# A change to a kernel

A Trainium2 kernel in raw Bass. Each change is traced through the code before it is run; then its result is given, and at the end why.

## The inputs

From the reference program:

~~~python
D_MODEL = 1024
BATCH = 1
SEQ = 256
DEPTH = 2
GRID_W = 64
CTX_LEN = 256
N_MOD = 6
HEAD_DIM = 64
N_DIR = 2
RMS_EPS = 1e-6
DN_HEADS = (3 * D_MODEL) // (8 * HEAD_DIM)
DN_HEAD_DIM = HEAD_DIM
DN_WIDTH = DN_HEADS * DN_HEAD_DIM
DN_CONV = 3
DN_CHUNK = 64
SW_Q_HEADS = (3 * D_MODEL) // (8 * HEAD_DIM)
SW_KV_HEADS = SW_Q_HEADS // 3
SW_HEAD_DIM = HEAD_DIM
SW_WIDTH = SW_Q_HEADS * SW_HEAD_DIM
SW_KV_WIDTH = SW_KV_HEADS * SW_HEAD_DIM
SW_WINDOW = 128
SW_BLOCK = 128
ROPE_THETA = 10000.0
NEG_INF = -1e30
HY_CH = D_MODEL - DN_WIDTH - SW_WIDTH
HY_ORDER = 2
HY_CONV = 3
HY_BANDS = 16
HY_EMB = 1 + 2 * HY_BANDS
HY_FFN = 64
HY_FAST_DECAY = 0.3
HY_SLOW_DECAY = 1.5
HY_TARGET = 1e-2
IN_SIZES = (3 * DN_WIDTH, DN_WIDTH, N_DIR * DN_HEADS, N_DIR * DN_HEADS, (HY_ORDER + 1) * HY_CH, SW_WIDTH, SW_KV_WIDTH, SW_KV_WIDTH)
N_IN = sum(IN_SIZES)
DENSE_FF = 256 * ((8 * D_MODEL // 3 + 255) // 256)
N_EXPERTS = 8
TOP_K = 2
EXPERT_FF = 7 * D_MODEL // 2
N_MOE = DEPTH // 2
~~~

The reference program's inputs, by name, type and shape:

~~~text
x: float32 [1, 256, 1024]
c: float32 [1, 1024]
ctx: float32 [1, 256, 1024]
c_ctx: float32 [1024]
w_mod: float32 [2, 1024, 6144]
b_mod: float32 [2, 6144]
norm_mix_g: float32 [2, 1024]
norm_ffn_g: float32 [2, 1024]
w_in: float32 [2, 1024, 2968]
dn_conv_w: float32 [2, 3, 1152]
dn_a_log: float32 [2, 2, 6]
dn_dt_bias: float32 [2, 2, 6]
dn_norm_g: float32 [2, 64]
hy_conv_w: float32 [2, 3, 768]
hy_w1: float32 [2, 33, 64]
hy_b1: float32 [2, 64]
hy_freq1: float32 [2, 64]
hy_w2: float32 [2, 64, 64]
hy_b2: float32 [2, 64]
hy_freq2: float32 [2, 64]
hy_w3: float32 [2, 64, 1024]
hy_b3: float32 [2, 1024]
hy_skip: float32 [2, 2, 256]
sw_sink: float32 [2, 6]
w_out: float32 [2, 1024, 1024]
ffn_w_gate: float32 [1, 1024, 2816]
ffn_w_up: float32 [1, 1024, 2816]
ffn_w_down: float32 [1, 2816, 1024]
moe_router: float32 [1, 1024, 8]
moe_w_gate: float32 [1, 8, 1024, 3584]
moe_w_up: float32 [1, 8, 1024, 3584]
moe_w_down: float32 [1, 8, 3584, 1024]
final_norm_g: float32 [1024]
~~~

## The kernel

This version passes the check below. Parts that the changes do not touch are left out, as marked.

~~~python
from contextlib import ExitStack
import numpy as np
import concourse.bass as bass
from concourse import mybir
P = 128
ALU = mybir.AluOpType
ACT = mybir.ActivationFunctionType
F32 = mybir.dt.float32
U32 = mybir.dt.uint32
X_AXIS = mybir.AxisListType.X
D_MODEL = 1024
SEQ = 256
N_TOK = 2 * SEQ
N_LAYERS = 2
HEAD = 64
# ... lines 16 to 19 left out
N_EXPERTS = 8
FFN_EXPERT = 3584
# ... lines 22 to 28 left out
KT = D_MODEL // P
TT = N_TOK // P
N_MOD_TILES = 6 * KT
PAIRS = DN_HEADS // 2
DIRS = 2
PROBS = DIRS * DN_HEADS
DN_TILES = 3 * PAIRS
HY_TILES = 3 * HY_CH // P
SW_TILES = SW_HEADS // 2
CHUNK = P
LEVELS = 7
C_DN, C_Z, C_A = 0, 1152, 1536
C_HY, C_Q, C_K, C_V = 1560, 2328, 2712, 2840
ABV = 24 + 2 * HEAD
SLOT = 2048
RING = 7
MOD_SLOTS = N_MOD_TILES // 2
IN_SLOTS = 12
# ... lines 47 to 55 stand in the diff
    [0, KT, KT, N_MOD_TILES, 3 * DN_TILES, 3 * HY_TILES, 1, 1, 1, 1, 1]).tolist()
def shape_constants():
    t = np.arange(P)
# ... lines 59 to 70 left out
    half, n = HEAD // 2, HEAD // 4
    inv = np.power(np.float32(10000.0), -np.arange(n, dtype=np.float32) / np.float32(n)).astype(np.float32)
    pos = np.arange(SEQ)
    for ch in range(P):
# ... lines 75 to 79 left out
        first = c % half < n
        k[ch + n if first else ch - n, K_ROT + ch] = -1.0 if first else 1.0
    for qt in range(2):
# ... lines 83 to 89 stand in the diff
    for base, tab in ((H_C, np.cos(ang)), (H_S, np.sin(ang)), (H_CT, np.cos(ang).T / SEQ),
                      (H_ST, -np.sin(ang).T / SEQ)):
# ... lines 92 to 100 left out
    both = np.stack([win, win], axis=1)
    both[0, 1] = 0.0
    h[:, H_WIN:H_WIN + 4 * HY_CH] = both.reshape(2, P, 2 * HY_CH).transpose(1, 0, 2).reshape(P, -1)
    return k, h
def build(nc, a, out):
    with ExitStack() as ctx:
        def sb(name, shape, dt=F32):
            return ctx.enter_context(nc.sbuf_tensor(name, shape, dt))
        def sem(name):
            return ctx.enter_context(nc.semaphore(name))
        ps = [ctx.enter_context(nc.psum_tensor(f"bank{i}", [P, 512], F32)) for i in range(8)]
        ring = sb("ring", [P, RING, SLOT])
        con = sb("con", [P, K_END])
        xT = sb("xT", [P, KT, N_TOK])
        hT = sb("hT", [P, KT, N_TOK])
# ... lines 116 to 119 left out
        cs = sb("cs", [P, KT, 2])
        mod = sb("mod", [P, N_MOD_TILES, 2])
        amul = sb("amul", [P, 2, KT, 2])
        rows = sb("rows", [P, 2 * PROBS + SW_HEADS])
        qkv = sb("qkv", [P, DN_TILES, N_TOK])
        zz = sb("zz", [P, PAIRS, N_TOK])
# ... lines 126 to 129 left out
        def carve(at, *shape):
            n = int(np.prod(shape))
            assert at + n <= WORK, (at, shape)
            v = work[:, at:at + n]
            if len(shape) == 2:
                v = v.rearrange("p (a b) -> p a b", a=shape[0])
            elif len(shape) == 3:
                v = v.rearrange("p (a b c) -> p a b c", a=shape[0], b=shape[1])
            return v, at + n
        SEG = lambda lo: (N_TOK - lo) // SEQ
        hy, at = carve(0, HY_TILES, N_TOK)
        qT, at = carve(at, SW_TILES, N_TOK)
        kT, after_proj = carve(at, N_TOK)
        hc, at = carve(after_proj, H_END)
        w3, at = carve(at, 4 * HY_CH)
        w12, at = carve(at, P)
        kre, at = carve(at, 2, 2 * HY_CH)
        kim, at = carve(at, 2, 2 * HY_CH)
        hy_scratch = at
        kern, at = carve(at, 2, 2, 2 * HY_CH)
        hh1, at = carve(at, SEQ)
        hh2, at = carve(at, SEQ)
        htmp, at = carve(at, SEQ)
# ... lines 153 to 158 stand in the diff
        pim, at = carve(at, 2, N_TOK)
        ptmp, at = carve(at, N_TOK)
        sc, at = carve(after_proj, 2, N_TOK)
        pT, at = carve(at, 2, N_TOK)
        rot, at = carve(at, 4, SEQ)
        st, at = carve(at, 2, 8)
        ktok, at = carve(0, TT, DN_HEADS * HEAD)
        vtok, at = carve(at, TT, DN_HEADS * HEAD)
        gt, at = carve(at, TT, PROBS)
        bt, at = carve(at, TT, PROBS)
        gc, at = carve(at, TT, PROBS)
        eg, at = carve(at, TT, PROBS)
        gtmp, at = carve(at, TT, PROBS)
        gtmp2, at = carve(at, TT, PROBS)
        kds, at = carve(at, PROBS)
        Amat, at = carve(at, PROBS, CHUNK)
        Xm, at = carve(at, PROBS, CHUNK)
        XT, at = carve(at, PROBS, CHUNK)
        Bm, at = carve(at, PROBS, CHUNK)
        QK, at = carve(at, PROBS, CHUNK)
        egb, at = carve(at, 2 * PAIRS, CHUNK)
        kb, at = carve(at, 2 * PAIRS, CHUNK)
        state, at = carve(at, 2 * PAIRS, P)
        kd, at = carve(at, 2 * PAIRS, P)
        rhs, at = carve(at, PROBS, HEAD)
        Am, at = carve(at, PROBS, CHUNK)
        qd, at = carve(at, 2 * PAIRS, CHUNK)
# ... lines 186 to 198 stand in the diff
        ident = con[:, K_ID:K_ID + P]
        ones = con[:, K_ONE:K_ONE + P]
        blk = con[:, K_BLK:K_BLK + P]
# ... lines 202 to 205 left out
        def row_loads(layer):
# ... lines 207 to 209 left out
            flat = lambda v: v.rearrange("a b -> (a b)")
# ... lines 211 to 229 left out
        HY_PHASES = 23
        phase = sem("phase")
# ... lines 232 to 237 stand in the diff
        conv_done = sem("conv_done")
        copy_done = sem("copy_done")
        score_ready, score_read = sem("score_ready"), sem("score_read")
        max_ready, exp_ready, prob_ready = sem("max_ready"), sem("exp_ready"), sem("prob_ready")
        turn_ready, turn_read = sem("turn_ready"), sem("turn_read")
        pv_ready, pv_read = sem("pv_ready"), sem("pv_read")
        am_ready, b_ready, b_copied = sem("am_ready"), sem("b_ready"), sem("b_copied")
        p_ready, x_done = sem("p_ready"), sem("x_done")
# ... lines 246 to 252 stand in the diff
        w_mod_v = a["w_mod"].rearrange("l (k p) n -> l p k n", p=P)
        NS = {"mod": MOD_SLOTS, "in": IN_SLOTS, "out": OUT_SLOTS}
        def wide(s):
            return ring[:, s % RING, :].rearrange("p (k n) -> p k n", k=KT)
        def deep(s):
            return ring[:, s % RING, :].rearrange("p (k n) -> p k n", k=2)
        in_tiles = ([("dn", i) for i in range(DN_TILES)] + [("z", i) for i in range(PAIRS)]
                    + [("hy", i) for i in range(HY_TILES)] + [("q", i) for i in range(SW_TILES)] + [("k", 0)])
        def halves(dst, src):
            return [(dst[:, 0:KT // 2], src[:, 0:KT // 2]), (dst[:, KT // 2:KT], src[:, KT // 2:KT])]
        def in_slot_loads(layer, j, s):
# ... lines 264 to 268 left out
            if pair[0][0] in ("q", "k") or pair[1][0] in ("q", "k"):
                loads = []
# ... lines 271 to 286 left out
        def out_slot_loads(layer, j, s):
# ... lines 288 to 291 left out
            return [(wide(s)[:, 0:5, :], plain), (wide(s)[0:HEAD, 5:8, :], sw[0]), (wide(s)[HEAD:P, 5:8, :], sw[1])]
        def gu_loads(wm, r, s):
            return halves(wide(s), wm[:, r * ROUND_F:(r + 1) * ROUND_F].rearrange("(k p) n -> p k n", p=P))
# ... lines 295 to 300 stand in the diff
            for r in range(1, n):
                yield "g", r
                yield "u", r
                yield "d", r - 1
            yield "d", n - 1
        plan = []
        for layer in range(N_LAYERS):
# ... lines 308 to 316 left out
            if layer == 0:
                for kind, r in round_order(DENSE_ROUNDS):
                    if kind == "d":
                        plan.append((lambda s, r=r: dn_loads(a["ffn_w_down"][0], r, s), (down_ready, KT * (r + 1))))
                    else:
# ... lines 322 to 333 stand in the diff
            n = S_MOE + j
            return counts[n % RING] + MOE_USE * (j // RING + 1)
        block = ctx.enter_context(nc.Block())
        @block.sync
        def _(sp):
            def load(loads, s):
                for dst, src in loads:
                    sp.dma_start(dst, src).then_inc(slot_full[s % RING], 16)
            for s, (loads, _) in enumerate(plan):
                if s == 0:
                    sp.dma_start(con[:, :], a["k_con"]).then_inc(setup_in, 16)
# ... lines 345 to 348 left out
                    sp.dma_start(vrow2[0:KT, :], a["c_ctx"].rearrange("(k p) -> k p", p=P)).then_inc(setup_in, 16)
                    sp.dma_start(vrow2[KT:2 * KT, :], a["c"][0].rearrange("(k p) -> k p", p=P)).then_inc(setup_in, 16)
                    sp.dma_start(vrow2[2 * KT:3 * KT, :],
                                 a["final_norm_g"].rearrange("(k p) -> k p", p=P)).then_inc(setup_in, 16)
                if s >= RING:
# ... lines 354 to 383 stand in the diff
            sp.wait_ge(out_done, 16)
        class Link:
            def __init__(self, eng, chain):
                self.eng, self.chain, self.n, self.phases, self.told = eng, chain, 0, 0, {}
            def __call__(self, ins):
                self.n += 1
                ins.then_inc(self.chain, 1)
                self.eng.wait_ge(self.chain, self.n)
            def end_phase(self):
                self.phases += 1
                self.eng.drain().then_inc(phase, 1)
                self.eng.wait_ge(phase, 4 * self.phases)
# ... lines 396 to 410 left out
        def over(ap, n):
            return ap.unsqueeze(2).to_broadcast([P, ap.shape[1], n])
# ... lines 413 to 418 stand in the diff
            mine = ("z", "q", "k")
            per = [sum(k not in mine for k in kinds), sum(k in mine for k in kinds)]
# ... lines 421 to 425 left out
        def _(pe):
            link = Link(pe, None)
            T = nc.tensor
            s = 0
            def full(s):
                pe.wait_ge(slot_full[s % RING], landed[s])
# ... lines 432 to 667 left out
            def gate_up(R, ft, sg, lo, first):
                if not first:
                    pe.wait_ge(act_ready, 2 * R + ft - 1)
                for which in range(2):
                    for k in range(KT):
                        last = T.matmul(ps[2 * ft + which][:, lo:N_TOK], wide(sg + which)[:, k, ft * P:(ft + 1) * P],
                                        hT[:, k, lo:N_TOK], start=(k == 0), stop=(k == KT - 1))
                last.then_inc(gu_ready, 1)
            def down(R, par, sd, lo, first):
                pe.wait_ge(act_ready, 2 * R + 2)
                for d in range(KT):
                    if not (first and d < 4):
                        pe.wait_ge(down_added, KT * R + d - 3)
                    for ft in range(2):
                        last = T.matmul(ps[4 + d % 4][:, lo:N_TOK], deep(sd)[:, ft, d * P:(d + 1) * P],
                                        act[:, par, ft, lo:N_TOK], start=(ft == 0), stop=(ft == 1))
                    last.then_inc(down_ready, 1)
            for layer in range(N_LAYERS):
                last_layer = layer == N_LAYERS - 1
                lo = SEQ if last_layer else 0
                pe.wait_ge(rows_in, ROW_LOADS * 16 * (layer + 1))
# ... lines 689 to 701 stand in the diff
                for j in range(IN_SLOTS):
                    full(s)
                    for half in range(2):
# ... lines 705 to 707 left out
                        if j == 0:
                            for tt in range(2):
                                for k in range(KT):
                                    last = T.matmul(ps[half][:, tt * ABV:(tt + 1) * ABV],
                                                    hT[:, k, (2 * half + tt) * P:(2 * half + tt + 1) * P],
                                                    wide(s)[:, k, 0:ABV], start=(k == 0), stop=(k == KT - 1))
                        else:
# ... lines 715 to 718 left out
                            for k in range(KT):
                                last = T.matmul(ps[n % 4][:, t0:N_TOK], wide(s)[:, k, half * P:(half + 1) * P],
                                                hT[:, k, t0:N_TOK], start=(k == 0), stop=(k == KT - 1))
                        last.then_inc(proj_ready, 1)
# ... lines 723 to 727 left out
                for j in range(OUT_SLOTS):
                    full(s)
                    for half in range(2):
# ... lines 731 to 733 left out
                        for k in range(KT):
                            last = T.matmul(ps[n % 4][:, lo:N_TOK], wide(s)[:, k, half * P:(half + 1) * P],
                                            hT[:, k, lo:N_TOK], start=(k == 0), stop=(k == KT - 1))
                        last.then_inc(mix_ready, 1)
# ... lines 738 to 755 left out
                else:
                    pe.wait_ge(router_in, 16)
                    for t in range(2):
# ... lines 759 to 792 stand in the diff
                for t in range(2):
                    T.transpose(ps[k][:, t * P:(t + 1) * P], hT[:, k, SEQ + t * P:SEQ + (t + 1) * P], ident)
# ... lines 795 to 797 left out
        def _(ac):
            link = Link(ac, act_chain)
            A = nc.scalar
# ... lines 801 to 808 left out
            def modulated(which, lo, base):
                for k in range(KT):
                    ac.wait_ge(normed, base + k + 1)
# ... lines 812 to 876 left out
            def delta(layer, lo):
# ... lines 878 to 897 left out
                for i in range(4):
# ... lines 899 to 912 left out
                    for lv in range(1, LEVELS):
                        for g, d, qs in GROUPS:
# ... lines 915 to 919 left out
                            ac.wait_ge(b_copied, ix + 1)
# ... lines 921 to 938 left out
            def silus(R, ft, lo, first):
                ac.wait_ge(gu_ready, 2 * R + ft + 1)
                if not first:
                    ac.wait_ge(act_ready, 2 * R + ft - 1)
                A.activation(sil[:, ft, lo:N_TOK], ps[2 * ft][:, lo:N_TOK], ACT.Silu).then_inc(sil_ready, 1)
            n_normed = 0
# ... lines 945 to 950 stand in the diff
                modulated(0, 0, n_normed)
                n_normed += KT
                kinds = ["abv"] * 2 + [k for k, _ in in_tiles]
                for n in range(2, len(kinds)):
                    kind, i = in_tiles[n - 2]
                    if kind == "hy":
                        continue
                    if kind == "dn":
                        who, per, upto = read_before(n)
                        ac.wait_ge(who, layer * per + upto)
                        link(A.activation(qkv[:, i, :], qkv[:, i, :], ACT.Silu))
                        continue
                    ac.wait_ge(proj_ready, layer * len(kinds) + n + 1)
                    _, per, upto = read_before(n)
                    if kind == "z":
                        A.activation(zz[:, i, lo:N_TOK], ps[n % 4][:, lo:N_TOK], ACT.Silu).then_inc(copy_done, 1)
                    elif kind == "q":
                        A.copy(qT[:, i, lo:N_TOK], ps[n % 4][:, lo:N_TOK]).then_inc(copy_done, 1)
                    else:
                        A.copy(kT[:, :], ps[n % 4][:, :]).then_inc(copy_done, 1)
                    ac.wait_ge(copy_done, layer * per + upto)
# ... lines 972 to 979 left out
                if not last_layer:
                    for r in range(DENSE_ROUNDS):
                        for ft in range(2):
                            silus(r, ft, lo, r == 0)
# ... lines 984 to 1001 stand in the diff
                ac.wait_ge(normed, n_normed + k + 1)
                link(A.activation(hT[:, k, SEQ:N_TOK], hT[:, k, SEQ:N_TOK], ACT.Copy,
# ... lines 1004 to 1009 left out
            ac.drain().then_inc(rows_out, 1)
            ended.append(link.phases)
        @block.vector
        def _(ve):
            link = Link(ve, dve_chain)
            V = nc.vector
            def tt(out, a_, b_, op):
                link(V.tensor_tensor(out, a_, b_, op))
# ... lines 1018 to 1155 left out
            def delta(layer, lo):
# ... lines 1157 to 1258 left out
                for j in range(PAIRS):
                    x_ = XT_flat(j)[:, lo:N_TOK]
                    link(V.reciprocal(x_, x_))
                    link(V.scalar_tensor_tensor(out=x_, in0=x_, scalar=vcol[:, V_DNG:V_DNG + 1], in1=zz[:, j, lo:N_TOK],
# ... lines 1263 to 1283 stand in the diff
                    for st_ in range(lo // SEQ, 2):
                        c = slice(st_ * SEQ, (st_ + 1) * SEQ)
                        last = V.scalar_tensor_tensor(out=xT[:, d, c], in0=ps[4 + d % 4][:, c],
                                                      scalar=mod[:, 5 * KT + d, st_:st_ + 1], in1=xT[:, d, c],
                                                      op0=ALU.mult, op1=ALU.add)
                    last.then_inc(down_added, 1)
            n_normed = 0
            for layer in range(N_LAYERS):
                last_layer = layer == N_LAYERS - 1
# ... lines 1293 to 1325 left out
                for n in range(KT):
                    ve.wait_ge(mix_ready, layer * KT + n + 1)
                    for st_ in range(lo // SEQ, 2):
                        c = slice(st_ * SEQ, (st_ + 1) * SEQ)
                        last = V.scalar_tensor_tensor(out=xT[:, n, c], in0=ps[n % 4][:, c],
                                                      scalar=mod[:, 2 * KT + n, st_:st_ + 1], in1=xT[:, n, c],
                                                      op0=ALU.mult, op1=ALU.add)
                    last.then_inc(mix_added, 1)
# ... lines 1334 to 1344 left out
                else:
                    link.end_phase()
                    link(V.tensor_copy(lg[:, :, :], ps[0][:, 0:16].rearrange("p (a b) -> p a b", a=2)))
                    for t in range(2):
                        link(V.max(top[:, t, :], lg[:, t, :]))
                        link(V.max_index(topi[:, t, :], top[:, t, :], lg[:, t, :]))
# ... lines 1351 to 1381 stand in the diff
            for k in range(4, KT):
                for t in range(2):
                    link(V.tensor_copy(hT[:, 2 * t + k // 4, k % 4 * P:(k % 4 + 1) * P], ps[k][:, t * P:(t + 1) * P]))
            ve.drain().then_inc(rows_out, 1)
            ended.append(link.phases)
        @block.gpsimd
        def _(po):
# ... lines 1389 to 1393 left out
            for layer in range(N_LAYERS):
                last_layer = layer == N_LAYERS - 1
                link(G.memset(hh2[HEAD:HEAD + 1, :], 1.0))
                for dst, src in row_loads(layer):
                    po.dma_start(dst, src).then_inc(rows_in, 16)
# ... lines 1399 to 1431 left out
                link.end_phase()
                if last_layer:
# ... lines 1434 to 1440 stand in the diff
            ended.append(link.phases)
        assert len(set(ended)) == 1, ended
# ... lines 1443 to 1461 left out
~~~

## The check

Each version is built for the chip and then run in the instruction-level simulator with its race detector on. The run must end, and the outputs must be finite and agree with the reference within bounds. A version can fail by a data race, a semaphore race, a deadlock, NaN or inf, wrong values, a read of memory that it has not written, or a refusal by the build. The simulator fills memory that was never written with NaN and refuses most reads of bytes that still belong to an earlier tile.

## Change 1, to the kernel above

~~~diff
--- before.py
+++ after.py
@@ -47,9 +47,13 @@
 OUT_SLOTS = KT // 2
 ROUND_F = 2 * P
 DENSE_ROUNDS = FFN_DENSE // ROUND_F
-MOE_ROUNDS = FFN_EXPERT // ROUND_F
+CAP = 128
+EXTRA = 3
+PASSES = N_EXPERTS + EXTRA
+MOE_F = 4 * P
+MOE_ROUNDS = FFN_EXPERT // MOE_F
 (K_ID, K_ONE, K_BLK, K_INC, K_LVL, K_COS, K_SIN, K_ROT, K_BAND, K_IOTA, K_END) = np.cumsum(
-    [0, P, P, P, 2 * P, 2 * LEVELS * P, SEQ, SEQ, P, 2 * N_TOK, 8]).tolist()
+    [0, P, P, P, 2 * P, 2 * LEVELS * P, SEQ, SEQ, P, 2 * N_TOK, P]).tolist()
 (H_C, H_S, H_CT, H_ST, H_WIN, H_FEAT, H_END) = np.cumsum(
     [0, 2 * SEQ, 2 * SEQ, 2 * SEQ, 2 * SEQ, 2 * 2 * HY_CH, SEQ]).tolist()
 (V_GMIX, V_GFFN, V_BMOD, V_DNC, V_HYC, V_DNG, V_FR1, V_B1, V_FR2, V_B2, V_END) = np.cumsum(
@@ -83,7 +87,7 @@
         q = qt * P + t
         far = np.abs(q[:, None] - pos[None]) > SW_WINDOW
         k[:, K_BAND + qt * N_TOK + SEQ:K_BAND + (qt + 1) * N_TOK] = np.where(far, -1e30, 0.0)
-    k[:, K_IOTA:K_IOTA + 8] = np.arange(8)
+    k[:, K_IOTA:K_IOTA + P] = np.arange(P)
     h = np.zeros((P, H_END), np.float32)
     m = np.arange(SEQ)
     ang = np.pi * np.mod(m[:, None] * (2 * m[None] + 1), 4 * SEQ) / (2 * SEQ)
@@ -153,6 +157,7 @@
         htmp2, at = carve(at, SEQ)
         hnorm, at = carve(at, 2 * HY_CH)
         hskip, at = carve(at, 2 * HY_CH)
+        modr, _ = carve(hy_scratch, N_MOD_TILES * P)
         ut, at = carve(hy_scratch, 2, N_TOK)
         x1t, at = carve(at, 2, N_TOK)
         pre, at = carve(at, 2, N_TOK)
@@ -186,13 +191,29 @@
         vnew = kb.rearrange("p a b -> p (a b)").rearrange("p (q d) -> p q d", q=PROBS)
         sil, at = carve(0, 2, N_TOK)
         act, at = carve(at, 2, 2, N_TOK)
-        geb, at = carve(at, N_EXPERTS, SEQ)
+        htok, at = carve(0, 2, D_MODEL)
+        sel, at = carve(at, 2, PASSES + 1, P)
+        selT, at = carve(at, PASSES + 1, SEQ)
+        xg, at = carve(at, KT, P)
+        msil, at = carve(at, MOE_F)
+        matok, at = carve(at, MOE_F)
+        aT, at = carve(at, 2, 4, P)
+        ytok, at = carve(at, D_MODEL)
+        gplace, at = carve(at, PASSES + 1)
         lg, at = carve(at, 2, 8)
-        gate, at = carve(at, 2, 8)
         top, at = carve(at, 2, 8)
         tix, at = carve(at, 2, 8)
         tmp8, at = carve(at, 2, 8)
+        mx, at = carve(at, 2, PASSES + 1)
+        gx, at = carve(at, 2, PASSES + 1)
+        rx, at = carve(at, 2, PASSES + 1)
+        over8, at = carve(at, 8)
+        incl8, at = carve(at, 8)
+        hot8, at = carve(at, 8)
+        prod8, at = carve(at, 2, 8)
+        metaf, at = carve(at, 1 + EXTRA)
         wr, at = carve(at, KT, N_EXPERTS)
+        meta = sb("meta", [P, 1 + EXTRA], mybir.dt.int32)
         topi = sb("topi", [P, 2, 8], U32)
         rms_r, at = carve(0, N_TOK)
         rms_s, at = carve(at, N_TOK)
@@ -232,6 +253,7 @@
         dve_chain, act_chain, pool_chain = sem("dve_chain"), sem("act_chain"), sem("pool_chain")
         slot_full = [sem(f"slot_full{i}") for i in range(RING)]
         setup_in, rows_in, router_in = sem("setup_in"), sem("rows_in"), sem("router_in")
+        mod_copied = sem("mod_copied")
         mod_ready = sem("mod_ready")
         normed = sem("normed")
         proj_ready = sem("proj_ready")
@@ -246,7 +268,11 @@
         mix_ready, mix_added = sem("mix_ready"), sem("mix_added")
         gu_ready, sil_ready, act_ready = sem("gu_ready"), sem("sil_ready"), sem("act_ready")
         down_ready, down_added = sem("down_ready"), sem("down_added")
-        up_done = sem("up_done")
+        slot_used = sem("slot_used")
+        xg_ready, matok_turned = sem("xg_ready"), sem("matok_turned")
+        aT_ready, y_copied = sem("aT_ready"), sem("y_copied")
+        gathered, scattered = sem("gathered"), sem("scattered")
+        meta_ready = sem("meta_ready")
         rows_out, out_done = sem("rows_out"), sem("out_done")
         w_in_v = a["w_in"].rearrange("l (k p) n -> l p k n", p=P)
         w_out_v = a["w_out"]
@@ -295,6 +321,8 @@
         def dn_loads(wm, r, s):
             src = wm[r * ROUND_F:(r + 1) * ROUND_F, :].rearrange("(k p) n -> p k n", p=P)
             return [(deep(s)[:, 0:1], src[:, 0:1]), (deep(s)[:, 1:2], src[:, 1:2])]
+        def half_k(s):
+            return ring[:, s % RING, :].rearrange("p (k n) -> p k n", k=4)
         def round_order(n):
             yield "g", 0
             yield "u", 0
@@ -322,12 +350,14 @@
                         w = a["ffn_w_gate" if kind == "g" else "ffn_w_up"][0]
                         plan.append((lambda s, r=r, w=w: gu_loads(w, r, s), (gu_ready, 2 * (r + 1))))
         S_MOE = len(plan)
-        MOE_ORDER = list(round_order(MOE_ROUNDS))
+        MOE_ORDER = [(kind, r, h) for kind, r in round_order(MOE_ROUNDS) for h in range(2)]
         assert len(MOE_ORDER) % RING == 0
         counts, landed = [0] * RING, []
         for n, (loads, _) in enumerate(plan):
             counts[n % RING] += 16 * len(loads(n))
             landed.append(counts[n % RING])
+        g_done, u_done, d_done = ([j + 1 for j, (kind, r, h) in enumerate(MOE_ORDER) if kind == x and h]
+                                  for x in "gud")
         MOE_USE = 32
         MOE_INC = MOE_USE * len(MOE_ORDER) // RING
         def moe_landed(j):
@@ -354,30 +384,36 @@
                     used, count = plan[s - RING][1]
                     sp.wait_ge(used, count)
                 load(loads(s), s)
-            def moe_load(e, j, w_used):
+            def moe_load(e, j):
                 s = S_MOE + j
-                kind, r = MOE_ORDER[j]
-                sp.wait_ge(*w_used)
+                kind, r, h = MOE_ORDER[j]
                 if kind == "d":
-                    src = a["moe_w_down"][0][bass.ds(e, 1), r * ROUND_F:(r + 1) * ROUND_F, :].rearrange(
-                        "e (k p) n -> p (e k) n", p=P)
-                    loads = [(deep(s)[:, 0:1], src[:, 0:1]), (deep(s)[:, 1:2], src[:, 1:2])]
+                    f0 = r * MOE_F + h * 2 * P
+                    src = a["moe_w_down"][0][bass.ds(e, 1), f0:f0 + 2 * P, :].rearrange("e (k p) n -> p (e k) n", p=P)
+                    load([(deep(s)[:, i:i + 1], src[:, i:i + 1]) for i in range(2)], s)
                 else:
                     wm = a["moe_w_gate" if kind == "g" else "moe_w_up"][0]
-                    src = wm[bass.ds(e, 1), :, r * ROUND_F:(r + 1) * ROUND_F].rearrange("e (k p) n -> p (e k) n", p=P)
-                    loads = halves(wide(s), src)
-                load(loads, s)
-            def moe_used(e, j):
-                kind, r = MOE_ORDER[j]
-                rr = r + DENSE_ROUNDS
-                return ((down_ready, e * (MOE_ROUNDS * KT) + KT * (rr + 1)) if kind == "d"
-                        else (gu_ready, e * (2 * MOE_ROUNDS) + 2 * (rr + 1)))
+                    src = wm[bass.ds(e, 1), h * 4 * P:(h + 1) * 4 * P, r * MOE_F:(r + 1) * MOE_F].rearrange(
+                        "e (k p) n -> p (e k) n", p=P)
+                    load([(half_k(s)[:, 2 * i:2 * i + 2], src[:, 2 * i:2 * i + 2]) for i in range(2)], s)
+            def moe_pass(pi, e):
+                for j in range(len(MOE_ORDER)):
+                    sp.wait_ge(slot_used, pi * len(MOE_ORDER) + (j - RING + 1))
+                    moe_load(e, j)
             for j in range(len(MOE_ORDER)):
-                moe_load(0, j, plan[S_MOE + j - RING][1] if j < RING else moe_used(0, j - RING))
+                if j < RING:
+                    sp.wait_ge(*plan[S_MOE + j - RING][1])
+                else:
+                    sp.wait_ge(slot_used, j - RING + 1)
+                moe_load(0, j)
             with sp.Fori(1, N_EXPERTS) as e:
-                for j in range(len(MOE_ORDER)):
-                    before = moe_used(e, j - RING) if j >= RING else moe_used(e - 1, j - RING + len(MOE_ORDER))
-                    moe_load(e, j, before)
+                moe_pass(e, e)
+            sp.wait_ge(meta_ready, 1)
+            n_over = sp.value_load(meta[0:1, 0:1], min_val=0, max_val=EXTRA)
+            with sp.Fori(0, EXTRA) as p:
+                with sp.If(p < n_over):
+                    e = sp.value_load(meta[0:1, bass.ds(p + 1, 1)], min_val=0, max_val=N_EXPERTS - 1)
+                    moe_pass(p + N_EXPERTS, e)
             sp.wait_ge(rows_out, 2)
             sp.dma_start(out[0].rearrange("(t p) n -> p t n", p=P),
                          hT[:, 0:4, :].rearrange("p (t k) n -> p t (k n)", t=2)).then_inc(out_done, 16)
@@ -413,6 +449,8 @@
         def jobs(layer):
             lat = [(1, i, h, t) for i in range(SW_TILES) for h in range(2) for t in range(2)]
             return lat if layer == N_LAYERS - 1 else lat + [(0,) + j[1:] for j in lat]
+        SIL0, A0, ADD0 = 2 * DENSE_ROUNDS, 2 * DENSE_ROUNDS, KT * DENSE_ROUNDS
+        PRIME = 2
         ATT_BASE = [0, len(jobs(0))]
         def read_before(n):
             kinds = ["abv"] * 2 + [k for k, _ in in_tiles]
@@ -689,13 +727,18 @@
                 T.transpose(ps[1][:, 0:V_END], vrow[0:V_END, :], ident[0:V_END, 0:V_END])
                 for j in range(MOD_SLOTS):
                     full(s)
-                    for half in range(2):
-                        m = 2 * j + half
-                        for k in range(KT):
-                            last = T.matmul(ps[0][:, 2 * m:2 * m + 2], wide(s)[:, k, half * P:(half + 1) * P],
-                                            cs[:, k, :], start=(k == 0), stop=(k == KT - 1))
+                    b = j // 2
+                    if j % 2 == 0 and b >= 6:
+                        pe.wait_ge(mod_copied, layer * MOD_SLOTS // 2 + b - 5)
+                    for k in range(KT):
+                        last = T.matmul(ps[2 + b % 6][0:2, j % 2 * 2 * P:(j % 2 + 1) * 2 * P], cs[:, k, :],
+                                        wide(s)[:, k, :], start=(k == 0), stop=(k == KT - 1))
                     last.then_inc(mod_ready, 1)
                     s += 1
+                for b in range(MOD_SLOTS // 2):
+                    pe.wait_ge(mod_copied, layer * MOD_SLOTS // 2 + b + 1)
+                    for m in range(4 * b, 4 * b + 4):
+                        T.transpose(ps[0][:, 2 * m:2 * m + 2], modr[0:2, m * P:(m + 1) * P], ident[0:2, 0:2])
                 link.end_phase()
                 link.end_phase()
                 rms(0)
@@ -759,34 +802,106 @@
                         for k in range(KT):
                             T.matmul(ps[0][:, 8 * t:8 * t + 8], hT[:, k, SEQ + t * P:SEQ + (t + 1) * P],
                                      wr[:, k, :], start=(k == 0), stop=(k == KT - 1))
-                    link.end_phase()
-                    link.end_phase()
-                    link.end_phase()
-                    link.end_phase()
-                    for e in range(N_EXPERTS):
+                    for t in range(2):
+                        for k in range(KT):
+                            T.transpose(ps[1 + 2 * t + k // 4][:, k % 4 * P:(k % 4 + 1) * P],
+                                        hT[:, k, SEQ + t * P:SEQ + (t + 1) * P], ident)
+                    link.end_phase()
+                    link.end_phase()
+                    link.end_phase()
+                    link.end_phase()
+                    inc = con[:, K_INC:K_INC + P]
+                    T.matmul(ps[0][:, 0:8], inc, mx[:, 0, 0:8], start=True, stop=True)
+                    T.matmul(ps[0][:, 8:16], ones, mx[:, 0, 0:8], start=True, stop=False)
+                    T.matmul(ps[0][:, 8:16], inc, mx[:, 1, 0:8], start=False, stop=True)
+                    T.matmul(ps[0][:, 16:24], ones, mx[:, 0, 0:8], start=True, stop=False)
+                    T.matmul(ps[0][:, 16:24], ones, mx[:, 1, 0:8], start=False, stop=True)
+                    link.end_phase()
+                    link.end_phase()
+                    for p in range(PASSES):
                         for t in range(2):
-                            T.matmul(ps[e // 2][:, (e % 2) * SEQ + t * P:(e % 2) * SEQ + (t + 1) * P],
-                                     gate[:, t, e:e + 1].to_broadcast([P, P]), ident, start=True, stop=True)
-                    link.end_phase()
-                    link.end_phase()
-                    with pe.Fori(0, N_EXPERTS) as e:
+                            T.transpose(ps[p // 2][:, (p % 2 * 2 + t) * P:(p % 2 * 2 + t + 1) * P], sel[:, t, p, :], ident)
+                            last = T.matmul(ps[7][:, p:p + 1], sel[:, t, p, :], gx[:, t, p:p + 1],
+                                            start=(t == 0), stop=(t == 1))
+                            if t and p < 2:
+                                last.then_inc(scattered if p else matok_turned, PRIME)
+                    link.end_phase()
+                    link.end_phase()
+                    def gather(pi):
+                        for k in range(KT):
+                            for t in range(2):
+                                last = T.matmul(ps[6 + k // 4][:, k % 4 * P:(k % 4 + 1) * P],
+                                                htok[:, t, k * P:(k + 1) * P],
+                                                sel[:, t, bass.ds(pi, 1), :].rearrange("p a b -> p (a b)"),
+                                                start=(t == 0), stop=(t == 1))
+                        last.then_inc(gathered, 1)
+                    def expert(pi):
+                        j = 0
                         def full_moe(j):
-                            pe.wait_ge(slot_full[(S_MOE + j) % RING], e * MOE_INC + moe_landed(j))
-                        j = 0
+                            pe.wait_ge(slot_full[(S_MOE + j) % RING], pi * MOE_INC + moe_landed(j))
+                        def project(bank, j):
+                            for h in range(2):
+                                full_moe(j + h)
+                                for k in range(4):
+                                    last = T.matmul(ps[bank][:, :], xg[:, 4 * h + k, :], half_k(S_MOE + j + h)[:, k, :],
+                                                    start=(h + k == 0), stop=(h + k == 4))
+                                last.then_inc(slot_used, 1)
+                        def turn(r):
+                            pe.wait_ge(act_ready, pi * MOE_ROUNDS + (A0 + r + 1))
+                            if r == 0:
+                                pe.wait_ge(down_added, (pi - 1) * KT + (ADD0 + 8))
+                            pe.wait_ge(aT_ready, pi * MOE_ROUNDS + (PRIME + r))
+                            for f in range(4):
+                                last = T.transpose(ps[3][:, f * P:(f + 1) * P], matok[:, f * P:(f + 1) * P], ident)
+                            last.then_inc(matok_turned, 1)
+                        def down(r, j):
+                            pe.wait_ge(aT_ready, pi * MOE_ROUNDS + (PRIME + r + 1))
+                            if r == 0:
+                                pe.wait_ge(y_copied, pi * 2 + PRIME)
+                            for h in range(2):
+                                full_moe(j + h)
+                                for f in range(2):
+                                    for half in range(2):
+                                        last = T.matmul(ps[4 + half][:, :], aT[:, r % 2, 2 * h + f, :],
+                                                        deep(S_MOE + j + h)[:, f, half * 512:(half + 1) * 512],
+                                                        start=(r + h + f == 0),
+                                                        stop=(r == MOE_ROUNDS - 1 and h + f == 2))
+                                last.then_inc(slot_used, 1)
+                        pe.wait_ge(xg_ready, pi + 1)
                         for r in range(MOE_ROUNDS):
-                            R = e * MOE_ROUNDS + (DENSE_ROUNDS + r)
-                            full_moe(j)
-                            full_moe(j + 1)
-                            for ft in range(2):
-                                gate_up(R, ft, S_MOE + j, lo, False)
+                            if r == 0:
+                                pe.wait_ge(down_added, (pi - 1) * KT + (ADD0 + 2))
+                            if r == 1:
+                                pe.wait_ge(down_added, (pi - 1) * KT + (ADD0 + 4))
+                            pe.wait_ge(sil_ready, pi * MOE_ROUNDS + (SIL0 + r - (r > 0)))
+                            project(r % 2, j)
                             j += 2
                             if r:
-                                full_moe(j)
-                                down(e * MOE_ROUNDS + (DENSE_ROUNDS + r - 1), (DENSE_ROUNDS + r - 1) % 2, S_MOE + j, lo,
-                                     False)
-                                j += 1
-                        full_moe(j)
-                        down(R, (DENSE_ROUNDS + MOE_ROUNDS - 1) % 2, S_MOE + j, lo, False)
+                                turn(r - 1)
+                            else:
+                                pe.wait_ge(down_added, (pi - 1) * KT + (ADD0 + 6))
+                            pe.wait_ge(act_ready, pi * MOE_ROUNDS + (A0 + r))
+                            project(2, j)
+                            j += 2
+                            if r:
+                                down(r - 1, j)
+                                j += 2
+                        turn(MOE_ROUNDS - 1)
+                        gather(pi + 1)
+                        down(MOE_ROUNDS - 1, j)
+                        pe.wait_ge(y_copied, pi * 2 + (PRIME + 2))
+                        for d in range(KT):
+                            last = T.matmul(ps[d // 2][:, d % 2 * SEQ:(d % 2 + 1) * SEQ], ytok[:, d * P:(d + 1) * P],
+                                            selT[:, bass.ds(pi, 1), :].rearrange("p a b -> p (a b)"),
+                                            start=True, stop=True)
+                            last.then_inc(scattered, 1)
+                    gather(0)
+                    with pe.Fori(0, N_EXPERTS) as pi:
+                        expert(pi)
+                    n_over = pe.value_load(meta[0:1, 0:1], min_val=0, max_val=EXTRA)
+                    with pe.Fori(0, EXTRA) as p:
+                        with pe.If(p < n_over):
+                            expert(p + N_EXPERTS)
                     link.end_phase()
             rms(SEQ)
             for k in range(KT):
@@ -945,6 +1060,9 @@
             for layer in range(N_LAYERS):
                 last_layer = layer == N_LAYERS - 1
                 lo = SEQ if last_layer else 0
+                for b in range(MOD_SLOTS // 2):
+                    ac.wait_ge(mod_ready, layer * MOD_SLOTS + 2 * b + 2)
+                    A.copy(modr[0:2, 4 * b * P:4 * (b + 1) * P], ps[2 + b % 6][0:2, :]).then_inc(mod_copied, 1)
                 link.end_phase()
                 link.end_phase()
                 rms(0)
@@ -984,18 +1102,60 @@
                     link.end_phase()
                 else:
                     link.end_phase()
+                    for n in range(4):
+                        link(A.copy(htok[:, n // 2, n % 2 * 512:(n % 2 + 1) * 512], ps[1 + n][:, :]))
                     link.end_phase()
                     link(A.activation(tmp8[:, :, 0:1], tmp8[:, :, 0:1], ACT.Exp))
                     link.end_phase()
                     link.end_phase()
                     link.end_phase()
-                    for e2 in range(2):
-                        link(A.copy(geb[:, 2 * e2:2 * e2 + 2, :], ps[e2][:, :].rearrange("p (a b) -> p a b", a=2)))
-                    link.end_phase()
-                    with ac.Fori(0, N_EXPERTS) as e:
+                    link.end_phase()
+                    link.end_phase()
+                    for b in range(6):
+                        w = min(2, PASSES - 2 * b)
+                        last = A.copy(selT[:, 2 * b:2 * b + w, :], ps[b][:, 0:w * SEQ].rearrange("p (a b) -> p a b", a=w))
+                        if b == 4:
+                            last.then_inc(aT_ready, PRIME)
+                        elif b == 5:
+                            last.then_inc(y_copied, PRIME)
+                        else:
+                            link(last)
+                    ac.wait_ge(y_copied, PRIME)
+                    link.end_phase()
+                    def fetch(pi):
+                        A.copy(xg[:, 0:4, :], ps[6][:, :].rearrange("p (a b) -> p a b", a=4))
+                        A.copy(xg[:, 4:8, :], ps[7][:, :].rearrange("p (a b) -> p a b", a=4)).then_inc(xg_ready, 1)
+                    def copy_turn(pi, r):
+                        ac.wait_ge(matok_turned, pi * MOE_ROUNDS + (PRIME + r + 1))
+                        if r >= 2:
+                            ac.wait_ge(slot_used, pi * len(MOE_ORDER) + (d_done[r - 2]))
+                        elif r == 0:
+                            ac.wait_ge(y_copied, pi * 2 + PRIME)
+                        A.copy(aT[:, r % 2, :, :], ps[3][:, :].rearrange("p (a b) -> p a b", a=4)).then_inc(aT_ready, 1)
+                    def expert(pi):
                         for r in range(MOE_ROUNDS):
-                            for ft in range(2):
-                                silus(e * MOE_ROUNDS + (DENSE_ROUNDS + r), ft, lo, False)
+                            ac.wait_ge(slot_used, pi * len(MOE_ORDER) + g_done[r])
+                            ac.wait_ge(act_ready, pi * MOE_ROUNDS + (A0 + r))
+                            A.activation(msil[:, :], ps[r % 2][:, :], ACT.Silu).then_inc(sil_ready, 1)
+                            if r:
+                                copy_turn(pi, r - 1)
+                        copy_turn(pi, MOE_ROUNDS - 1)
+                        fetch_next(pi)
+                        ac.wait_ge(slot_used, (pi + 1) * len(MOE_ORDER))
+                        ac.wait_ge(scattered, pi * KT + PRIME)
+                        for half in range(2):
+                            A.copy(ytok[:, half * 512:(half + 1) * 512], ps[4 + half][:, :]).then_inc(y_copied, 1)
+                    def fetch_next(pi):
+                        ac.wait_ge(gathered, pi + 2)
+                        fetch(pi + 1)
+                    ac.wait_ge(gathered, 1)
+                    fetch(0)
+                    with ac.Fori(0, N_EXPERTS) as pi:
+                        expert(pi)
+                    n_over = ac.value_load(meta[0:1, 0:1], min_val=0, max_val=EXTRA)
+                    with ac.Fori(0, EXTRA) as p:
+                        with ac.If(p < n_over):
+                            expert(p + N_EXPERTS)
                     link.end_phase()
             rms(SEQ)
             for k in range(KT):
@@ -1263,21 +1423,12 @@
                                                 op0=ALU.mult, op1=ALU.mult))
                     tt(hT[:, j, lo:N_TOK], hT[:, j, lo:N_TOK], x_, ALU.mult)
                 link.end_phase()
-            def gated(R, ft, par, lo, first, e=None):
+            def gated(R, ft, par, lo, first):
                 ve.wait_ge(sil_ready, 2 * R + ft + 1)
                 if not first:
                     ve.wait_ge(down_ready, KT * (R - 1))
-                if e is None:
-                    V.tensor_tensor(act[:, par, ft, lo:N_TOK], sil[:, ft, lo:N_TOK], ps[2 * ft + 1][:, lo:N_TOK],
-                                    ALU.mult).then_inc(act_ready, 1)
-                else:
-                    link_sil(V.tensor_tensor(act[:, par, ft, lo:N_TOK], sil[:, ft, lo:N_TOK],
-                                             ps[2 * ft + 1][:, lo:N_TOK], ALU.mult), 2 * R + ft)
-                    V.tensor_tensor(act[:, par, ft, lo:N_TOK], act[:, par, ft, lo:N_TOK],
-                                    geb[:, bass.ds(e, 1), :].rearrange("p a b -> p (a b)"), ALU.mult).then_inc(act_ready, 1)
-            def link_sil(ins, n):
-                ins.then_inc(up_done, 1)
-                ve.wait_ge(up_done, n - 2 * DENSE_ROUNDS + 1)
+                V.tensor_tensor(act[:, par, ft, lo:N_TOK], sil[:, ft, lo:N_TOK], ps[2 * ft + 1][:, lo:N_TOK],
+                                ALU.mult).then_inc(act_ready, 1)
             def add_down(R, lo):
                 for d in range(KT):
                     ve.wait_ge(down_ready, KT * R + d + 1)
@@ -1351,31 +1502,69 @@
                     link(V.tensor_copy(tix[:, :, :], topi[:, :, :]))
                     tt(tmp8[:, :, 0:1], top[:, :, 1:2], top[:, :, 0:1], ALU.subtract)
                     link.end_phase()
+                    for x_ in (mx, gx, rx):
+                        link(V.memset(x_[:, :, :], 0.0))
+                    link(V.memset(sel[:, :, PASSES, :], 0.0))
                     link.end_phase()
                     link(V.tensor_scalar(tmp8[:, :, 1:2], tmp8[:, :, 0:1], 1.0, None, ALU.add))
                     link(V.reciprocal(tmp8[:, :, 2:3], tmp8[:, :, 1:2]))
                     tt(tmp8[:, :, 3:4], tmp8[:, :, 2:3], tmp8[:, :, 0:1], ALU.mult)
+                    iota = con[:, K_IOTA:K_IOTA + 8]
                     for t in range(2):
-                        for n in range(2):
-                            link(V.tensor_scalar(top[:, t, :], con[:, K_IOTA:K_IOTA + 8], tix[:, t, n:n + 1],
-                                                 tmp8[:, t, 2 + n:3 + n], ALU.is_equal, ALU.mult))
-                            if n == 0:
-                                link(V.tensor_copy(gate[:, t, :], top[:, t, :]))
-                            else:
-                                tt(gate[:, t, :], gate[:, t, :], top[:, t, :], ALU.add)
-                    link.end_phase()
-                    link.end_phase()
-                    for e2 in range(2, 4):
-                        link(V.tensor_copy(geb[:, 2 * e2:2 * e2 + 2, :], ps[e2][:, :].rearrange("p (a b) -> p a b", a=2)))
-                    link.end_phase()
-                    with ve.Fori(0, N_EXPERTS) as e:
+                        first, second = tix[:, t, 0:1], tix[:, t, 1:2]
+                        for x_, w in ((mx, None), (gx, tmp8)):
+                            ops = (ALU.is_equal,) if w is None else (ALU.is_equal, ALU.mult)
+                            w1, w2 = (None, None) if w is None else (w[:, t, 2:3], w[:, t, 3:4])
+                            link(V.tensor_scalar(x_[:, t, 0:8], iota, first, w1, *ops))
+                            link(V.tensor_scalar(top[:, t, :], iota, second, w2, *ops))
+                            tt(x_[:, t, 0:8], x_[:, t, 0:8], top[:, t, :], ALU.add)
+                    link.end_phase()
+                    link.end_phase()
+                    link(V.tensor_scalar(rx[:, :, 0:8], ps[0][:, 0:16].rearrange("p (a b) -> p a b", a=2), -1.0, None,
+                                         ALU.add))
+                    link(V.tensor_scalar(over8[:, :], ps[0][:, 16:24], float(CAP), None, ALU.is_gt))
+                    link(V.tensor_tensor_scan(incl8[:, :], ones[:, 0:8], over8[:, :], 0.0, ALU.mult, ALU.add))
+                    link(V.tensor_copy(metaf[:, 0:1], incl8[:, 7:8]))
+                    for p in range(EXTRA):
+                        link(V.scalar_tensor_tensor(out=hot8[:, :], in0=incl8[:, :], scalar=float(p + 1), in1=over8[:, :],
+                                                    op0=ALU.is_equal, op1=ALU.mult))
+                        tt(prod8[:, 0, :], hot8[:, :], iota, ALU.mult)
+                        link(V.tensor_reduce(metaf[:, p + 1:p + 2], prod8[:, 0, :], X_AXIS, ALU.add))
+                        for x_ in (mx, gx, rx):
+                            tt(prod8[:, :, :], x_[:, :, 0:8], hot8.unsqueeze(1).to_broadcast([P, 2, 8]), ALU.mult)
+                            link(V.tensor_reduce(x_[:, :, 8 + p], prod8[:, :, :], X_AXIS, ALU.add))
+                        link(V.tensor_scalar(rx[:, :, 8 + p], rx[:, :, 8 + p], -float(CAP), None, ALU.add))
+                    V.tensor_copy(meta[:, :], metaf[:, :]).then_inc(meta_ready, 1)
+                    ve.wait_ge(meta_ready, 1)
+                    for p in range(PASSES):
+                        for t in range(2):
+                            link(V.tensor_scalar(sel[:, t, p, 0:CAP], con[:, K_IOTA:K_IOTA + CAP], rx[:, t, p:p + 1],
+                                                 mx[:, t, p:p + 1], ALU.is_equal, ALU.mult))
+                            if CAP < P:
+                                link(V.memset(sel[:, t, p, CAP:P], 0.0))
+                    link.end_phase()
+                    link.end_phase()
+                    link(V.tensor_copy(gplace[:, 0:PASSES], ps[7][:, 0:PASSES]))
+                    link.end_phase()
+                    def expert(pi):
+                        gate_col = gplace[:, bass.ds(pi, 1)]
                         for r in range(MOE_ROUNDS):
-                            R = e * MOE_ROUNDS + (DENSE_ROUNDS + r)
-                            for ft in range(2):
-                                gated(R, ft, (DENSE_ROUNDS + r) % 2, lo, False, e)
-                            if r:
-                                add_down(e * MOE_ROUNDS + (DENSE_ROUNDS + r - 1), lo)
-                        add_down(R, lo)
+                            ve.wait_ge(sil_ready, pi * MOE_ROUNDS + (SIL0 + r + 1))
+                            ve.wait_ge(slot_used, pi * len(MOE_ORDER) + u_done[r])
+                            ve.wait_ge(matok_turned, pi * MOE_ROUNDS + (PRIME + r))
+                            V.scalar_tensor_tensor(out=matok[:, :], in0=msil[:, :], scalar=gate_col, in1=ps[2][:, :],
+                                                   op0=ALU.mult, op1=ALU.mult).then_inc(act_ready, 1)
+                        for d in range(KT):
+                            ve.wait_ge(scattered, pi * KT + (PRIME + d + 1))
+                            V.scalar_tensor_tensor(out=xT[:, d, SEQ:N_TOK], in0=ps[d // 2][:, d % 2 * SEQ:(d % 2 + 1) * SEQ],
+                                                   scalar=mod[:, 5 * KT + d, 1:2], in1=xT[:, d, SEQ:N_TOK],
+                                                   op0=ALU.mult, op1=ALU.add).then_inc(down_added, 1)
+                    with ve.Fori(0, N_EXPERTS) as pi:
+                        expert(pi)
+                    n_over = ve.value_load(meta[0:1, 0:1], min_val=0, max_val=EXTRA)
+                    with ve.Fori(0, EXTRA) as p:
+                        with ve.If(p < n_over):
+                            expert(p + N_EXPERTS)
                     link.end_phase()
             rms(SEQ, n_normed)
             link.end_phase()
@@ -1434,7 +1623,7 @@
                     po.dma_start(wr[:, :, :], a["moe_router"][0].rearrange("(k p) e -> p k e", p=P)).then_inc(router_in, 16)
                 for _ in range(4):
                     link.end_phase()
-                for _ in range(7 if last_layer else 1):
+                for _ in range(9 if last_layer else 1):
                     link.end_phase()
             for _ in range(5):
                 link.end_phase()
~~~

### Trace

1. The diff, hunk by hunk.
   - Constants: CAP 128, EXTRA 3, PASSES 11, MOE_F 512, MOE_ROUNDS 7; K_IOTA grows to 128 columns.
   - Carves: `modr` at `hy_scratch`; new MoE buffers from 0; `wr` moves; `meta` is int32 in SBUF.
   - Semaphores: `mod_copied`, `slot_used`, `xg_ready`, `matok_turned`, `aT_ready`, `y_copied`, `gathered`, `scattered`, `meta_ready`; `up_done` goes.
   - Plan and SP: 42 half loads per pass, 8 passes plus up to 3 conditional ones.
   - PE: modulation into rows of ps[2..7], then transposes into ps[0]; router, ranks, selections, experts.
   - ACT: `modr`, `htok`, `selT`, `xg`, `msil`, `aT`, `ytok`.
   - DVE: ranks, `sel`, gating, the addition into `xT`.
   - Pool: 9 phases in place of 7.

2. Ring. 7 rounds × 3 kinds × 2 halves = 42, a multiple of RING 7. A gate or up half covers 4 k-tiles × 512 = 2048 floats, a down half 2 × 1024 = 2048; each is one slot. Two DMAs give 32, which is MOE_USE. In pass 0 load 7 waits `slot_used` 1; in pass 1 load 0 waits 42-6 = 36, which is the 36th use, j = 35, in the same slot. Load 41 of pass 7 waits 7·42+35 = 329, again seven uses back. The PE increments once per half, in load order g, u, d. It closes.

3. Is EXTRA enough? There are 512 assignments; four experts over 128 need 516, so at most three are over. One expert has at most 256 tokens, so one extra pass of 128 serves it. Conditional passes are contiguous because `p < n_over` starts at 0. SP waits `meta_ready`; the other engines pass phase barriers after it. It closes.

4. Phases in the MoE. The PE has four, then two after the counts, two after the selections, one at the end: 9. ACT has 1, 2 around `htok`, 3 to 7, 8 after `selT`, 9. DVE has 9 likewise, and Pool `range(9 ...)`. Columns 0 to 7 of `mx`, which the counts read, are complete before barrier 4 and the counts follow it; `sel` is complete before barrier 6 and the transposes follow. The memsets fill columns 8 to 11 first. `sel` pass 11, which `gather(pi + 1)` reads on the last extra pass, is zeroed. It closes.

5. Accumulation flags. `stop=(h + k == 4)` is met only at h=1, k=3; down's only at h=f=1. The rank groups in ps[0] run one after another, so one group's start clears no open group. The groups in ps[7] are also sequential. It closes.

6. Modulation banks. `ps[2 + b % 6][0:2, ...]` takes j=0 and j=1 for b=0. ACT waits `mod_ready` at `2 * b + 2`, so both halves of the bank are done before it reads. For b=6 the PE waits `mod_copied` 1, for b=11 it waits 6: the copy of the bank's earlier holder. The 12 copies cover 48·128 columns of `modr`. This closes as to banks.

7. What else lives under `modr`? From the carves, `hy_scratch` is 3072+1536+512+3328+1024+128+1024+1024 = 11648, so `modr` spans 11648 to 17792. `hskip` starts at 11648+2048+4·256+512 = 15232 and ends at 15744, which is exactly the b=7 copy, on partitions 0 and 1. The PE waits all of `rows_in` before modulation. If `row_loads` fills `hskip` there, its two rows would be overwritten in order, giving wrong values. The destinations are in left-out lines, so this stays a suspicion. The `hh2` memset is on partition 64, clear of `modr`. WORK is also left out; the other carves printed reach 17196.

8. `wr` now starts at 12480, under `kb` (11820 to 12588) of the delta phase. Its DMA follows a phase barrier, but which step that barrier ends is left out. It remains open, with no printed line against it.

9. Expert pipeline, pass 0. SIL0 and A0 are 22, ADD0 88, matching the dense totals for 11 rounds. The gate bank r=2 waits `sil_ready` 23, the Silu of round 0, which read ps[0]. The up bank waits the previous `act_ready`. `turn` r=0 waits `aT_ready` 2, the priming, and r=1 waits 3, so ps[3] has been copied. ACT's `copy_turn` r=2 waits `d_done[0]` = 10, the uses of aT[0]. In pass 1 the first gate waits `down_added` 90, both halves of bank 0 added; then 92, 94, 96 for banks 1 to 3. These close.

10. `gather(1)` follows `turn(6)` and writes ps[6], ps[7]; ACT's earlier fetch was waited through `xg_ready`. `fetch(1)` overwrites `xg` only after `gathered`, which follows the last projection on the PE; the Trainium skill says that matmuls complete in program order. ps[4], ps[5] are rewritten only after `y_copied` pi·2+2. It closes.

11. Scatter. The PE writes `ps[d // 2][:, d % 2 * SEQ:(d % 2 + 1) * SEQ]` and runs `last.then_inc(scattered, 1)` for every d, with no wait between d=0 and d=1. DVE runs `ve.wait_ge(scattered, pi * KT + (PRIME + d + 1))` and reads the same half bank. At pi=0 the count becomes 3 after d=0: DVE may read ps[0] columns 0 to 255 while the PE writes ps[0] columns 256 to 511 for d=1. Does any wait separate them? The DVE's next wait, for 4, stands after the first read; the PE waits on nothing until the next pass.

12. The columns differ, so the bytes do not overlap. The Trainium skill's PSUM page states that a TensorE write and a VectorE read in one bank and quadrant collide even at disjoint columns. All 128 partitions are used by both, so all four quadrants are shared. The matmul for d=1 is next in the PE's queue, its operands already ready, so overlap is the ordinary schedule. The same pair recurs at d=2/3, 4/5 and 6/7, in every pass. By contrast step 6 waits for both halves, and the dense `add_down` alternates whole banks.

13. Remaining places. GpSimd touches no PSUM. The two-source DVE gating has one tensor in PSUM (ps[2]) and one in SBUF, which is legal. The scatter add likewise has one PSUM input. `meta` takes fp32 to int32 by a DVE copy of small integers, exact. No cyclic wait appears: PE, ACT and DVE each wait on earlier work of the others.

14. Ranking. The unordered pair on one PSUM bank in the scatter follows from printed lines and is met in the first expert pass. The possible overwrite of `hskip` comes earlier in the kernel but would show only at the output comparison, and it rests on left-out lines; so does the size of WORK. The forecast is a PSUM bank conflict between the scatter matmul of an odd d and the DVE read of the even d before it, with wrong values as the next possibility if that conflict is not reported.

Verdict before the run: it fails with a data race (chance of passing: 30 in 100).

### Result

The version failed with a data race.

~~~text
PsumBankConflict: PSUM bank conflict (core 0): DVE READ(bank0) and the earlier PE WRITE(bank0) both use PSUM bank 0, partitions 0-31, and nothing orders them: the earlier instruction is PE instruction #4936 and engine DVE is only synchronized with PE instructions through #4935.
Prior Instruction I-8122 :  PE Matmult out=[dt.float32@bank0_set+256:[[512, 128], [1, 256]]] in=[dt.float32@work_set:R[PE_tmp_8119][[18500, 128], [1, 256]], dt.float32@work_set+11392:[[18500, 128], [1, 128]]] start_tensor_calc=True stop_tensor_calc=True tile_size=(128, 128) tile_position=(0, 0)  update:S[scattered]++1
Current Instruction I-15155 : DVE TensorScalarPtr wait:S[scattered]>=R[DVE_tmp_15152] out=[dt.float32@xT_set+256:[[4096, 128], [1, 256]]] in=[dt.float32@bank0_set:[[512, 128], [1, 256]], dt.float32@mod_set+81:[[96, 128], [1, 1]], dt.float32@xT_set+256:[[4096, 128], [1, 256]]] op0=AluOpType.mult reverse0=False op1=AluOpType.add reverse1=False apply_transpose=False is_tensor_scalar_addr=False is_scalar_tensor_tensor=True is_tensor_tensor_scan=False negate_second_output=False  update:S[down_added]++1
~~~

## Trying a fix

Steps 11 and 12 found it. PE #4936, I-8122, is the d=1 scatter into `bank0_set+256`; I-15155 is DVE's d=0 read of `bank0_set`, ordered only through #4935. DVE must wait for both scatters of a bank, PRIME + 2 for d=0 and d=1; pairs 2/3, 4/5 and 6/7 need the same.

~~~diff
--- before.py
+++ after.py
@@ -1556,5 +1556,5 @@
                                                    op0=ALU.mult, op1=ALU.mult).then_inc(act_ready, 1)
                         for d in range(KT):
-                            ve.wait_ge(scattered, pi * KT + (PRIME + d + 1))
+                            ve.wait_ge(scattered, pi * KT + (PRIME + d // 2 * 2 + 2))
                             V.scalar_tensor_tensor(out=xT[:, d, SEQ:N_TOK], in0=ps[d // 2][:, d % 2 * SEQ:(d % 2 + 1) * SEQ],
                                                    scalar=mod[:, 5 * KT + d, 1:2], in1=xT[:, d, SEQ:N_TOK],
~~~

The waits become PRIME plus 2, 2, 4, 4, 6, 6, 8, 8, so each bank is read only after both of its scatters. The PE issues all eight without waiting for DVE, so no cycle appears, and the total per pass stays KT. The next pass still waits for the additions before it reuses these banks. The main remaining risk is wrong values, if left-out loads fill `hskip` before the `modr` copies; `wr` is a lesser one. Chance of passing: 64 in 100.

The patched version gave wrong values.

~~~text
output 0 (1, 256, 1024): relative error 1.243e-01 (under 2e-2 is asked for); farthest at (0, 117, 274): 1.6204837560653687 for 0.35260912775993347
~~~

### A second try, on top of the first

The PSUM conflict is gone, so the first cause and patch hold; a second fault, hidden until the output comparison, now shows. The message gives a relative error of 0.1243 in output 0. Recounted, `hy_scratch` is 11648, `modr` takes columns 11648 to 17792 and `hskip` 15232 to 15744. ACT's b=7 copy writes 11648 + 3584 = 15232 to 15744 on partitions 0 and 1. `row_loads` likely fills `hskip`; the PE waits `rows_in` before modulation and ACT waits `mod_ready`, so the overwrite is ordered and no race is reported. The added `modr` carve set this off. The expert path shows no arithmetic slip. A repair must keep the two apart. Moving `modr` finds no clear 6144 columns between `hc`, `w3`, `w12` and `hskip`, so `hskip` moves behind it.

~~~diff
--- before.py
+++ after.py
@@ -157,5 +157,5 @@
         htmp2, at = carve(at, SEQ)
         hnorm, at = carve(at, 2 * HY_CH)
-        hskip, at = carve(at, 2 * HY_CH)
+        hskip, _ = carve(hy_scratch + N_MOD_TILES * P, 2 * HY_CH)
         modr, _ = carve(hy_scratch, N_MOD_TILES * P)
         ut, at = carve(hy_scratch, 2, N_TOK)
~~~

`hskip` now takes 17792 to 18304, behind `modr` and inside the row of 18500 that the first message prints for `work_set`. The next carve restarts at `hy_scratch`, so nothing else shifts, and the highest other printed carve ends at 17196. The risks are a left-out carve that uses those columns, another left-out load still under `modr`, or a values fault elsewhere. The exact overlap outweighs them. Chance of passing: 80 in 100.

The patched version passed the check.

The run bears out both patches together: moving `hskip` alone turned wrong values into a pass, so the guess that left-out loads fill `hskip` fits. They cure both faults, though nothing was run on a chip. The scatter wait gives up only the overlap of DVE's even-d read with the odd-d matmul in one bank; `modr` stays. The run does not show which loads fill `hskip`, nor that every left-out carve is clear of its new columns in all uses.

## Why change 1 failed

For the scatter, the message itself gives the rule: one engine's read and another's write in the same bank and partitions need an order, even at disjoint columns. The Trainium skill's PSUM page says the same for bank and quadrant. Before the change the reader waited for whole banks: the dense `down` gives each d its own bank, `ps[4 + d % 4]`, with one increment after it.

For `hskip`, the rule is lifetime. Data loaded before modulation and read after it may share no bytes with a buffer written during modulation. The load of `hskip` stands in left-out lines. If it is one of `row_loads`, semaphores put it before ACT's copy, and an ordered overwrite is no race, so the comparison of outputs is what caught it. Before the change the modulation matmuls went straight into ps[0], and no `modr` existed in `work`.

A run on the chip could go wrong at the scatter: the skill reports `PSUM_COLLISION` and wrong reads for a TensorE write against a VectorE read, at disjoint columns too. The overlap there depends on timing (not run).

The trace in hindsight. The forecast named the failure and its cause rightly. Steps 11 and 12 decided it: the wait of 3 at d=0, and the rule by bank and quadrant rather than by column.

Step 7 was right to keep its suspicion. The overlap of the b=7 copy with `hskip` was a second fault, hidden until the first was mended: the next run gave wrong values, and moving `hskip` alone made the patched version pass. Its other doubt, the size of WORK, is settled too: the message's row of 18500 holds `modr`, which ends at 17792, and the moved `hskip`, which ends at 18304.

Step 8 left `wr` open. The patched version keeps it at 12480 and passes, so its place did no harm that the check shows, though the printed lines do not say why.

To carry over. When two matmul outputs share one PSUM bank and each signals its own completion, check that each read by another engine is ordered against every write into that bank and quadrant, not only against the write of the columns it reads. Either the reader waits for the last of the writes, as in the patch, or the writer waits for the read before its next write. When a new buffer is carved over old ones, list what is loaded or computed before it is written and read after: an ordered overwrite raises no race.
